# A change to a kernel

A Trainium2 kernel in Tile for eight cores. Each change is traced through the code before it is run; then its result is given, and at the end why.

## The inputs

From the reference program:

~~~python
D_MODEL = 1024
BATCH = 1
SEQ = 512
DEPTH = 1
D_RNN = D_MODEL
RNN_BLOCKS = 16
RNN_BLOCK_W = D_RNN // RNN_BLOCKS
CONV_W = 4
LRU_C = 8.0
HEAD_DIM = 64
N_Q_HEADS = D_MODEL // HEAD_DIM
N_KV_HEADS = 4
GQA_GROUP = N_Q_HEADS // N_KV_HEADS
WINDOW = 128
ATTN_BLOCK = WINDOW
ROPE_THETA = 10000.0
Q_W = N_Q_HEADS * HEAD_DIM
KV_W = N_KV_HEADS * HEAD_DIM
D_FF = 4 * D_MODEL
PLE_DIM = 256
NORM_EPS = 1e-6
IN_WIDTHS = [D_RNN, D_RNN, Q_W, KV_W, KV_W, D_MODEL, D_MODEL]
IN_TOTAL = int(sum(IN_WIDTHS))
SPLIT_IDX = [int(v) for v in np.cumsum(IN_WIDTHS)[:-1]]
kernel_name = 'hybrid_rglru_swa_sink_gated_block'
_drawn_inputs = setup_float32
def setup_float32(seed: int = 0) -> dict:
    key = jax.random.key(0)
    ks = jax.random.split(key, 24)
    f32 = jnp.float32
    L = DEPTH
    def nrm(k, shape, scale):
        return jax.random.normal(k, shape, f32) * scale
    u = jax.random.uniform(ks[10], (L, D_RNN), f32, minval=0.9, maxval=0.999)
    s_a = u ** (1.0 / LRU_C)
    lru_lambda = jnp.log(s_a) - jnp.log1p(-s_a)
    return {
        'x': nrm(ks[0], (BATCH, SEQ, D_MODEL), 1.0),
        'p': nrm(ks[1], (DEPTH, BATCH, SEQ, PLE_DIM), 1.0),
        'g_mix': 1.0 + nrm(ks[2], (L, D_MODEL), 0.02),
        'w_in': nrm(ks[3], (L, D_MODEL, IN_TOTAL), D_MODEL ** -0.5),
        'conv_w': nrm(ks[4], (L, CONV_W, D_RNN), CONV_W ** -0.5),
        'conv_b': nrm(ks[5], (L, D_RNN), 0.01),
        'w_rg': nrm(ks[6], (L, RNN_BLOCKS, RNN_BLOCK_W, RNN_BLOCK_W), RNN_BLOCK_W ** -0.5),
        'b_rg': nrm(ks[7], (L, D_RNN), 0.01),
        'w_ig': nrm(ks[8], (L, RNN_BLOCKS, RNN_BLOCK_W, RNN_BLOCK_W), RNN_BLOCK_W ** -0.5),
        'b_ig': nrm(ks[9], (L, D_RNN), 0.01),
        'lru_lambda': lru_lambda,
        'w_rnn_proj': nrm(ks[11], (L, D_RNN, D_MODEL), D_RNN ** -0.5),
        'q_gain': 1.0 + nrm(ks[12], (L, HEAD_DIM), 0.02),
        'k_gain': 1.0 + nrm(ks[13], (L, HEAD_DIM), 0.02),
        'sinks': nrm(ks[14], (L, N_Q_HEADS), 0.5),
        'w_attn_proj': nrm(ks[15], (L, Q_W, D_MODEL), Q_W ** -0.5),
        'w_out': nrm(ks[16], (L, D_MODEL, D_MODEL), D_MODEL ** -0.5),
        'g_mlp': 1.0 + nrm(ks[17], (L, D_MODEL), 0.02),
        'w_up': nrm(ks[18], (L, D_MODEL, D_FF), D_MODEL ** -0.5),
        'w_down': nrm(ks[19], (L, D_FF, D_MODEL), D_FF ** -0.5),
        'g_ple': 1.0 + nrm(ks[20], (L, D_MODEL), 0.02),
        'w_ple_gate': nrm(ks[21], (L, D_MODEL, D_MODEL), D_MODEL ** -0.5),
        'w_ple_proj': nrm(ks[22], (L, PLE_DIM, D_MODEL), PLE_DIM ** -0.5),
    }
def setup_float32(seed=0):
    import zlib
    import numpy as np
    out = dict(_drawn_inputs(seed))
    spreads = {}
    factors = {'g_mix': 7.687,
     'conv_b': 9.256,
     'b_rg': 57.987,
     'b_ig': 51.896,
     'q_gain': 8.0,
     'k_gain': 8.0,
     'sinks': 64.0,
     'g_mlp': 17.072,
     'g_ple': 200.0,
     'w_ple_gate': 29.144,
     'p': 8.0,
     'w_ple_proj': 8.0}
    for name, (base, spread) in spreads.items():
        noise = np.random.default_rng([zlib.crc32(name.encode()), seed]).standard_normal(out[name].shape)
        drawn = base * np.exp(spread * noise) if base else spread * noise
        out[name] = __import__('jax').numpy.asarray(drawn.astype(out[name].dtype))
    for name, factor in factors.items():
        out[name] = (out[name] * factor).astype(out[name].dtype)
    return out
def setup_inputs():
    return {k: jnp.asarray(v).astype(jnp.bfloat16) for k, v in setup_float32(0).items()}
~~~

## The kernel

This version passes the check below.

~~~python
import numpy as np
import concourse.bass as bass
import concourse.tile as tile
from concourse import mybir
from concourse.masks import make_identity
AF = mybir.ActivationFunctionType
ALU = mybir.AluOpType
AX = mybir.AxisListType
BF = mybir.dt.bfloat16
F32 = mybir.dt.float32
ALL = ("core_a", "core_b", "hbm")
GROUPS = [list(range(8))]
EPS = 1e-6
NEG = -1e30
def input_shard_spec():
    return {
        "x": (None, ALL, None),
        "conv_w": (None, None, ALL),
        "conv_b": (None, ALL),
        "w_rg": (None, ALL, None, None),
        "b_rg": (None, ALL),
        "w_ig": (None, ALL, None, None),
        "b_ig": (None, ALL),
        "lru_lambda": (None, ALL),
        "w_rnn_proj": (None, None, ALL),
        "sinks": (None, ALL),
        "w_attn_proj": (None, None, ALL),
        "w_out": (None, None, ALL),
        "g_mlp": (None, ALL),
        "w_up": (None, None, ALL),
        "w_down": (None, ALL, None),
        "g_ple": (None, ALL),
        "w_ple_gate": (None, None, ALL),
        "w_ple_proj": (None, None, ALL),
    }
def _tables():
    inv = 10000.0 ** (-np.arange(0, 64, 2, dtype=np.float32) / np.float32(64))
    ang = np.arange(512, dtype=np.float32)[:, None] * inv[None, :].astype(np.float32)
    c, s = np.cos(ang).astype(np.float32), np.sin(ang).astype(np.float32)
    both = np.stack([c.reshape(4, 128, 32), s.reshape(4, 128, 32)], 0)
    return np.ascontiguousarray(both.transpose(2, 0, 1, 3).reshape(128, 256))
def kernel(tc, ins, outs):
    nc = tc.nc
    out = outs[0]
    V, S, G, T = nc.vector, nc.scalar, nc.gpsimd, nc.tensor
    ET = mybir.EngineType
    table = nc.inline_tensor(_tables())
    with (
        tc.tile_pool(name="w", bufs=1) as wp,
        tc.tile_pool(name="ex", bufs=1) as xp,
        tc.tile_pool(name="sb", bufs=1) as sp,
        tc.tile_pool(name="tmp", bufs=2) as tp,
        tc.tile_pool(name="ps", bufs=1, space=bass.MemoryType.PSUM) as pp,
    ):
        ring = [0]
        def bank(name, b, shape=(128, 512), dt=F32):
            return pp.tile(list(shape), dt, name=name, tag=f"b{b}", bufs=1)
        def mm(name, shape=(128, 512), dt=F32):
            ring[0] += 1
            return bank(name, ring[0] % 6, shape, dt)
        def tps(name, shape=(128, 1024)):
            return pp.tile(list(shape), BF, name=name, tag="tp", bufs=2)
        def sb(name, shape, dt=F32):
            return sp.tile(list(shape), dt, name=name)
        xh = [xp.tile([128, 4, 8, 64], BF, name=f"xh{c}") for c in range(2)]
        xo = xp.tile([64, 8, 128], BF, name="xo")
        CH = tuple((128 * t, 128 * t + 128) for t in range(4))
        u_all, m_all, h_all = ([xp.tile([128, 8, hi - lo], BF, name=f"{n}_all{c}") for c, (lo, hi) in enumerate(CH)]
                               for n in "umh")
        o_all = [xp.tile([128, 8, 128], BF, name=f"o_all{t}") for t in range(4)]
        s1_all = [xp.tile([128, 8, 2], F32, name=f"s1_all{c}") for c in range(2)]
        d_all = [xp.tile([128, 8, 128], BF, name=f"d_all{t}") for t in range(4)]
        x2_all = [xp.tile([128, 8, 128], BF, name=f"x2_all{t}") for t in range(4)]
        s2_all = [xp.tile([128, 8, 1], F32, name=f"s2_all{t}") for t in range(4)]
        y_all = [xp.tile([128, 8, 128], BF, name=f"y_all{t}") for t in range(4)]
        shared = xh + [xo] + u_all + o_all + m_all + h_all + s1_all + d_all + x2_all + s2_all + y_all
        xs = sb("xs", (128, 512), BF)
        gmb = sb("gmb", (128, 512), BF)
        nc.sync.dma_start(out=xs[:], in_=ins["x"][0].rearrange("t (h c) -> h t c", h=2))
        nc.sync.dma_start(out=gmb[:], in_=ins["g_mix"][0].rearrange("(h c) -> h c", h=2).unsqueeze(1).broadcast_to([2, 64, 512]))
        pid = nc.scalar.partition_id()
        w_in = ins["w_in"][0]
        def cols(dst, start, n, eng):
            eng.dma_start(out=dst, in_=w_in[:, bass.ds(start, n)].rearrange("(k p) f -> p k f", p=128))
        wx, wg, wga, wgb = (wp.tile([128, 8, 128], BF, name=n) for n in ("wx", "wg", "wga", "wgb"))
        wqkv = wp.tile([128, 8, 256], BF, name="wqkv")
        cols(wx[:], pid * 128, 128, nc.scalar)
        cols(wqkv[:, :, 0:128], pid * 128 + 2048, 128, nc.scalar)
        wkv = w_in[:, 3072:3584].rearrange("(k p) (a f) -> p k a f", p=128, a=2)
        gain = sb("gain", (128, 2, 64), BF)
        nc.sync.dma_start(out=gain[:, 0, :], in_=ins["q_gain"][0:1, :].broadcast_to([128, 64]))
        nc.sync.dma_start(out=gain[:, 1, :], in_=ins["k_gain"][0:1, :].broadcast_to([128, 64]))
        tab = sb("tab", (128, 2, 4, 32))
        nc.sync.dma_start(out=tab[:].rearrange("p a t d -> p (a t d)"), in_=table[:, :])
        vec = sb("vec", (10, 128), BF)
        for i, n in enumerate(("g_mlp", "g_ple")):
            nc.sync.dma_start(out=vec[8 + i:9 + i, :], in_=ins[n][0:1, :])
        wgs = sb("wgs", (128, 2, 64), BF)
        sink_b = sb("sink_b", (128, 2), BF)
        xt = sb("xt", (64, 8, 128), BF)
        idb = sb("idb", (128, 128), BF)
        onec = sb("onec", (128, 1))
        pm = sb("pm", (128, 2, 64))
        mhalf = sb("mhalf", (128, 6))
        zero = sb("zero", (128, 128), BF)
        v_sb = sb("v_sb", (128, 4, 65), BF)
        V.memset(zero[:], 0.0)
        epsc = sb("epsc", (128, 1))
        V.memset(epsc[:], EPS)
        V.memset(mhalf[:], -0.5)
        V.memset(onec[:], 1.0)
        oneb = sb("oneb", (128, 1), BF)
        V.memset(oneb[:], 1.0)
        one8 = sb("one8", (128, 8))
        V.memset(one8[:], 1.0)
        V.memset(v_sb[:, :, 64:65], 1.0)
        with tc.collective(
            replica_groups=GROUPS, sems=len(shared), shared_outs=[a[:] for a in shared]
        ) as cc, tc.manual_schedule(engines={ET.PE, ET.Activation, ET.DVE, ET.Pool, ET.SP}):
            sem = dict(zip([a.name for a in shared], cc.sems))
            def exchange(dst, src, **pattern):
                inc = cc.remote_dma_broadcast_einops(dst[:], src, remote_sem=sem[dst.name], **pattern)
                cc.wait_inc(sem[dst.name], inc, acquire=[dst[:]])
            def gather(dst, src):
                exchange(dst, src, repeat="R p f -> S p R f")
            def a2a(dst, src):
                exchange(dst, src, rearrange="R p S f -> S p R f")
            make_identity(nc, idb[:])
            for i, n in enumerate(("conv_b", "b_rg", "b_ig", "lru_lambda")):
                G.dma_start(out=vec[i:i + 1, :], in_=ins[n][0:1, :])
            G.dma_start(out=vec[4:8, :], in_=ins["conv_w"][0])
            G.dma_start(out=wgs[:, 0, :], in_=ins["w_rg"][0].rearrange("b i j -> (b i) j"))
            G.dma_start(out=wgs[:, 1, :], in_=ins["w_ig"][0].rearrange("b i j -> (b i) j"))
            G.dma_start(out=sink_b[:], in_=ins["sinks"][0:1, :].broadcast_to([128, 2]))
            dum = sb("dum", (128, 1))
            S.activation(dum[:], onec[:], AF.Sqrt)
            wps = bank("warm", 5)
            def spin(n):
                w = wps
                for i in range(n):
                    T.matmul(w[:, 0:128], zero[:], zero[:], start=True, stop=True)
            ssx = sb("ssx", (128, 1))
            jx = tp.tile([128, 512], BF, name="jx", bufs=1)
            V.tensor_tensor_reduce(out=jx[:], in0=xs[:], in1=xs[:], scale=1.0, scalar=0.0,
                                   op0=ALU.mult, op1=ALU.add, accum_out=ssx[:])
            for h in range(2):
                hs = slice(64 * h, 64 * h + 64)
                V.tensor_copy(pm[hs, :, :], idb[hs, hs].unsqueeze(1).broadcast_to([64, 2, 64]))
            sxp = bank("sxp", 0, (128, 1))
            spin(12)
            T.matmul(sxp[:], pm[:].rearrange("p a b -> p (a b)"), ssx[:], start=True, stop=True)
            rx = sb("rx", (128, 1))
            S.activation(rx[:], sxp[:], AF.Sqrt, scale=1.0 / 1024, bias=epsc[:])
            V.reciprocal(rx[:], rx[:])
            spin(9)
            hx = sb("hx", (128, 512), BF)
            hxT = [sb(f"hxT{c}", (128, 4, 64), BF) for c in range(2)]
            for c in range(2):
                cs = slice(256 * c, 256 * c + 256)
                V.scalar_tensor_tensor(out=hx[:, cs], in0=xs[:, cs], scalar=rx[:], in1=gmb[:, cs],
                                       op0=ALU.mult, op1=ALU.mult)
            for c in range(2):
                hps = tps(f"hps{c}", (128, 256))
                for j in range(2):
                    T.transpose(hps[:, 128 * j:128 * j + 128], hx[:, 256 * c + 128 * j:256 * c + 128 * j + 128], idb[:])
                V.tensor_copy(hxT[c][:].rearrange("p a b -> p (a b)"), hps[:])
                exchange(xh[c], hxT[c][:], repeat="R p c t -> S p c R t")
            G.memset(wqkv[0:1, 0, 128:129], 0.0)
            pid2 = nc.sync.partition_id()
            for a in range(2):
                nc.sync.dma_start(out=wqkv[:, :, 128 + 64 * a:192 + 64 * a],
                                  in_=wkv[:, :, a, bass.ds((pid2 // 2) * 64, 64)])
            cols(wg[:], pid2 * 128 + 1024, 128, nc.sync)
            cols(wga[:], pid2 * 128 + 3584, 128, nc.sync)
            cols(wgb[:], pid2 * 128 + 4608, 128, nc.sync)
            nc.sync.dma_start(out=xt[:].rearrange("p s f -> p (s f)"), in_=ins["x"][0])
            p_sb = sb("p_sb", (128, 4, 256), BF)
            nc.sync.dma_start(out=p_sb[:], in_=ins["p"][0, 0].rearrange("(t p) f -> p t f", p=128))
            def load_w(name, key, n, k=8):
                w = wp.tile([128, k, n], BF, name=name)
                nc.sync.dma_start(out=w[:], in_=ins[key][0].rearrange("(k p) f -> p k f", p=128))
                return w
            wpp = load_w("wpp", "w_ple_proj", 128, 2)
            wrp = load_w("wrp", "w_rnn_proj", 128)
            wap = load_w("wap", "w_attn_proj", 128)
            wo = load_w("wo", "w_out", 128)
            wu = wp.tile([128, 8, 512], BF, name="wu")
            wu_in = ins["w_up"][0].rearrange("(k p) f -> p k f", p=128)
            def load_wu(k):
                nc.sync.dma_start(out=wu[:, 2 * k:2 * k + 2, :], in_=wu_in[:, 2 * k:2 * k + 2, :])
            load_wu(0)
            load_wu(1)
            load_wu(2)
            wd = wp.tile([128, 4, 1024], BF, name="wd")
            wd_in = ins["w_down"][0].rearrange("(k p) f -> p k f", p=128)
            wpg = wp.tile([128, 8, 128], BF, name="wpg")
            spin(10)
            hT = {}
            for c in range(2):
                for j in range(2):
                    for h in range(2):
                        hT[4 * h + 2 * c + j] = xh[c][:, 2 * j + h].rearrange("p r t -> p (r t)")
            KO = [0, 4, 1, 5, 2, 6, 3, 7]
            vps = tps("vps", (128, 10))
            T.transpose(vps[:], vec[:], idb[0:10, 0:10])
            spin(10)
            cv = sb("cv", (128, 10))
            sp_ = sb("sp_", (128, 1))
            hb = sb("hb", (128, 2))
            c8 = sb("c8", (128, 1))
            gq = sb("gq", (128, 2, 64))
            V.tensor_scalar(out=gq[:, 0, :], in0=gain[:, 0, :], scalar1=0.125, scalar2=None, op0=ALU.mult)
            V.tensor_copy(gq[:, 1, :], gain[:, 1, :])
            gn = sb("gn", (128, 2, 32))
            V.tensor_scalar(out=gn[:], in0=gq[:, :, 32:64], scalar1=-1.0, scalar2=None, op0=ALU.mult)
            rc = sb("rc", (128, 4, 3, 64))
            rs = sb("rs", (128, 4, 3, 64))
            for h, g in ((0, 0), (1, 0), (2, 1)):
                bc = [128, 4, 32]
                V.tensor_mul(rc[:, :, h, 0:32], tab[:, 0], gq[:, g:g + 1, 0:32].broadcast_to(bc))
                V.tensor_mul(rc[:, :, h, 32:64], tab[:, 0], gq[:, g:g + 1, 32:64].broadcast_to(bc))
                V.tensor_mul(rs[:, :, h, 0:32], tab[:, 1], gn[:, g:g + 1, :].broadcast_to(bc))
                V.tensor_mul(rs[:, :, h, 32:64], tab[:, 1], gq[:, g:g + 1, 0:32].broadcast_to(bc))
                if h == 0:
                    V.tensor_copy(cv[:], vps[:])
                    V.tensor_scalar(out=hb[:], in0=cv[:, 1:3], scalar1=0.5, scalar2=None, op0=ALU.mult)
                    S.activation(sp_[:], cv[:, 3:4], AF.Softplus, scale=-1.0)
                    S.activation(dum[:], sp_[:], AF.Tanh)
            V.tensor_scalar(out=c8[:], in0=sp_[:], scalar1=-8.0, scalar2=None, op0=ALU.mult)
            sink = sb("sink", (128, 2, 2))
            nsink = sb("nsink", (128, 2, 2))
            V.tensor_copy(sink[:], sink_b[:].unsqueeze(1).broadcast_to([128, 2, 2]))
            V.tensor_scalar(out=nsink[:], in0=sink[:], scalar1=-1.0, scalar2=None, op0=ALU.mult)
            id2 = sb("id2", (64, 64), BF)
            V.tensor_scalar(out=id2[:], in0=idb[0:64, 0:64], scalar1=2.0, scalar2=None, op0=ALU.mult)
            gh = sb("gh", (128, 1))
            V.tensor_scalar(out=gh[:], in0=cv[:, 8:9], scalar1=0.5, scalar2=None, op0=ALU.mult)
            wrg, wig = sb("wrg", (128, 128), BF), sb("wig", (128, 128), BF)
            for w, i in ((wrg, 0), (wig, 1)):
                G.memset(w[:], 0.0)
                for b in range(2):
                    G.tensor_copy(w[64 * b:64 * b + 64, 64 * b:64 * b + 64], wgs[64 * b:64 * b + 64, i, :])
            mask = sb("mask", (128, 2, 128))
            G.memset(mask[:], 0.0)
            G.affine_select(out=mask[:, 0, :], in_=mask[:, 0, :], compare_op=ALU.is_ge, fill=NEG, base=-1,
                            pattern=[[1, 128]], channel_multiplier=-1)
            G.affine_select(out=mask[:, 1, :], in_=mask[:, 1, :], compare_op=ALU.is_ge, fill=NEG, base=0,
                            pattern=[[-1, 128]], channel_multiplier=1)
            def z_part(ps, w, ks):
                for k in ks:
                    T.matmul(ps[:], w[:, k, :], hT[k], start=(k == KO[0]), stop=(k == KO[-1]))
            qps_ = [bank(f"qkv{i}", 1 + i, (128, 2, 256)) for i in range(2)]
            def qkv_mm(p, i, ks):
                t = 2 * p + i
                for k in ks:
                    T.matmul(qps_[p][:, i, :], hT[k][:, t * 128:(t + 1) * 128], wqkv[:, k, :],
                             start=(i == 0 and k == KO[0]), stop=(i == 1 and k == KO[-1]))
            zx = bank("zx", 0)
            z_part(zx, wx, KO[:4])
            z_part(zx, wx, KO[4:])
            for lo in (0, 128):
                for t in range(2):
                    for k in KO:
                        T.matmul(qps_[0][:, t, lo:lo + 128], hT[k][:, t * 128:(t + 1) * 128], wqkv[:, k, lo:lo + 128],
                                 start=(lo == 0 and t == 0 and k == KO[0]), stop=(lo == 128 and t == 1 and k == KO[-1]))
            qkv_mm(1, 0, KO)
            xc = sb("xc", (128, 512))
            S.activation(xc[:], zx[:], AF.Identity, scale=cv[:, 7:8], bias=cv[:, 0:1])
            xcb = sb("xcb", (128, 512), BF)
            for d in range(1, 4):
                dst = xc if d < 3 else xcb
                V.scalar_tensor_tensor(out=dst[:, d:512], in0=zx[:, 0:512 - d], scalar=cv[:, 7 - d:8 - d],
                                       in1=xc[:, d:512], op0=ALU.mult, op1=ALU.add)
                if d == 2:
                    G.tensor_copy(xcb[:, 0:3], xc[:, 0:3])
            qT = sb("qT", (128, 4, 128), BF)
            kT = sb("kT", (128, 4, 128), BF)
            rq_, ro_ = {}, {}
            def qk_square(p):
                ps = qps_[p]
                sq = tp.tile([128, 6, 64], F32, name="sq")
                S.activation(sq[:].rearrange("p (a b) d -> p a (b d)", a=2), ps[:, :, 0:192], AF.Square)
                return sq
            def v_copy(p):
                S.activation(v_sb[:, 2 * p:2 * p + 2, 0:64], qps_[p][:, :, 192:256], AF.Copy)
            def qk_sum(p, sq):
                ss = tp.tile([128, 6], F32, name="ss")
                V.tensor_reduce(out=ss[:], in_=sq[:], axis=AX.X, op=ALU.add)
                rq = tp.tile([128, 2, 3], F32, name="rq")
                rq_[p] = rq
                ss_[p] = ss
                if p == 0:
                    k_rstd(0)
            ss_ = {}
            def k_rstd(p):
                rq, ss = rq_[p], ss_[p]
                rf = rq[:].rearrange("p a b -> p (a b)")
                G.tensor_scalar(out=rf, in0=ss[:], scalar1=1.0 / 64, scalar2=EPS, op0=ALU.mult, op1=ALU.add)
                G.tensor_tensor(out=rq[:, :, 2], in0=rq[:, :, 2], in1=mhalf[:, 0:2], op=ALU.pow)
            def q_rstd(p):
                rq = rq_[p]
                G.tensor_tensor(out=rq[:, :, 0:2], in0=rq[:, :, 0:2],
                                in1=mhalf[:, 0:4].rearrange("p (a b) -> p a b", a=2), op=ALU.pow)
            def rope_t1(p):
                t1 = tp.tile([128, 2, 3, 64], F32, name="t1")
                t2 = tp.tile([128, 2, 3, 64], F32, name="t2")
                qr = tp.tile([128, 2, 3, 64], BF, name="qr")
                ro_[p] = (t1, t2, qr)
                V.tensor_mul(t1[:], qps_[p][:, :, 0:192].rearrange("p t (h d) -> p t h d", h=3),
                             rc[:, 2 * p:2 * p + 2])
            def rope_t2(p, halves=(0, 1)):
                t1, t2, qr = ro_[p]
                ps = qps_[p][:, :, 0:192].rearrange("p t (h d) -> p t h d", h=3)
                ts_ = slice(2 * p, 2 * p + 2)
                for a in halves:
                    lo, hi = 32 * a, 32 - 32 * a
                    V.tensor_mul(t2[:, :, :, lo:lo + 32], ps[:, :, :, hi:hi + 32], rs[:, ts_, :, lo:lo + 32])
            def q_add(p):
                t1, t2, qr = ro_[p]
                V.tensor_add(qr[:, :, 0:2, :], t1[:, :, 0:2, :], t2[:, :, 0:2, :])
            def k_scale(p):
                t1, t2, qr = ro_[p]
                G.tensor_add(t1[:, :, 2, :], t1[:, :, 2, :], t2[:, :, 2, :])
                G.tensor_mul(qr[:, :, 2, :], t1[:, :, 2, :], rq_[p][:, :, 2:3].broadcast_to([128, 2, 64]))
            def q_T(p):
                t1, t2, qr = ro_[p]
                qps = tps(f"qps{p}", (128, 2, 128))
                for i in range(2):
                    T.transpose(qps[:, i, :], qr[:, i, 0:2, :].rearrange("p h d -> p (h d)"), idb[:])
                kq_[p] = [(qT, qps)]
            def k_T(p):
                t1, t2, qr = ro_[p]
                kps = tps(f"kps{p}", (128, 2, 128))
                for i in range(2):
                    for h in range(2):
                        T.transpose(kps[64 * h:64 * h + 64, i, :], qr[:, i, 2, :], idb[:])
                kq_[p].append((kT, kps))
            kq_ = {}
            def kq_copy(p, which=(0, 1)):
                for w in which:
                    dst, src = kq_[p][w]
                    V.tensor_copy(dst[:, 2 * p:2 * p + 2, :], src[:])
            s_, pb_, es_ = {}, {}, {}
            def scores(c):
                s_[c] = [bank(f"sps{c}{h}", ((0, 1), (1, 4))[c][h], (128, 2, 256)) for h in range(2)]
                for i in range(2):
                    n = 2 * c + i
                    for h in range(2):
                        hs = slice(64 * h, 64 * h + 64)
                        sps = s_[c][h]
                        if n == 0:
                            T.matmul(sps[:, 0, 128:256], qT[hs, 0, :], kT[hs, 0, :], start=True, stop=True)
                        else:
                            T.matmul(sps[:, i, :], qT[hs, n, :], kT[hs, n - 1:n + 1, :].rearrange("p a b -> p (a b)"),
                                     start=True, stop=True)
            mx_, pb_, pT_s = {}, {}, {}
            def max_i(c, i, heads=(0, 1)):
                if i == 0 and 0 in heads:
                    mx_[c] = tuple(tp.tile([128, 2, 2], F32, name=n) for n in ("mx", "nm", "ea")) + (
                        tp.tile([128, 2, 2, 256], F32, name="sv"),)
                    pb_[c] = tp.tile([128, 2, 2, 256], BF, name="pb")
                    pT_s[c] = tp.tile([128, 2, 2, 2, 128], BF, name="pT")
                mx, nm, ea, sv = mx_[c]
                for h in heads:
                    lo = 128 if 2 * c + i == 0 else 0
                    V.tensor_tensor_reduce(out=sv[:, i, h, lo:256], in0=s_[c][h][:, i, lo:256],
                                           in1=mask[:].rearrange("p a b -> p (a b)")[:, lo:256],
                                           scale=1.0, scalar=NEG, op0=ALU.add, op1=ALU.max,
                                           accum_out=mx[:, i, h:h + 1])
            def max_fin(c, i, fill=None):
                mx, nm, ea, sv = mx_[c]
                V.scalar_tensor_tensor(out=nm[:, i], in0=mx[:, i], scalar=-1.0, in1=rq_[c][:, i, 0:2],
                                       op0=ALU.mult, op1=ALU.mult)
                if fill:
                    fill()
                V.tensor_tensor(out=nm[:, i], in0=nm[:, i], in1=nsink[:, i], op=ALU.min)
            def ea_add(c, i):
                mx, nm, ea, sv = mx_[c]
                V.tensor_add(ea[:, i], nm[:, i], sink[:, i])
            def exps(c, i):
                mx, nm, ea, sv = mx_[c]
                for h in range(2):
                    lo = 128 if 2 * c + i == 0 else 0
                    S.activation(pb_[c][:, i, h, lo:256], sv[:, i, h, lo:256], AF.Exp, bias=nm[:, i, h:h + 1],
                                 scale=rq_[c][:, i, h:h + 1])
                S.activation(ea[:, i], ea[:, i], AF.Exp)
            o_sb = [sb(f"o_sb{t}", (128, 128), BF) for t in range(4)]
            pps_ = {}
            def p_T_mm(c, i):
                lo = 1 if 2 * c + i == 0 else 0
                pps = tps(f"pps{c}{i}", (128, 2, 2, 128))
                for h in range(2):
                    for a in range(lo, 2):
                        T.transpose(pps[:, h, a, :], pb_[c][:, i, h, a * 128:(a + 1) * 128], idb[:])
                pps_[c, i] = pps
            def p_T(c, i):
                lo = 1 if 2 * c + i == 0 else 0
                V.tensor_copy(pT_s[c][:, i, :, lo:2, :], pps_[c, i][:, :, lo:2, :])
            ops_ = {}
            def pv_mm(c, i):
                pT = pT_s[c]
                if i == 0:
                    ops_[c] = bank("ops0", 0, (128, 2, 2, 65)) if c == 0 else bank("ops1", 5, (128, 2, 2, 65))
                n = 2 * c + i
                for h in range(2):
                    for a in range(1 if n == 0 else 0, 2):
                        T.matmul(ops_[c][:, i, h, :], pT[:, i, h, a, :], v_sb[:, n - 1 + a, :],
                                 start=(a == 1 if n == 0 else a == 0), stop=(a == 1))
            ot_, otp_ = {}, {}
            def pv_out(c, i, fill=(None, None)):
                ops, ea = ops_[c], mx_[c][2]
                den = tp.tile([128, 2], F32, name="den")
                V.tensor_add(den[:], ops[:, i, :, 64], ea[:, i])
                if fill[0]:
                    fill[0]()
                V.reciprocal(den[:], den[:])
                if fill[1]:
                    fill[1]()
                ot = tp.tile([128, 2, 64], BF, name="ot")
                V.tensor_mul(ot[:], ops[:, i, :, 0:64], den[:].unsqueeze(2).broadcast_to([128, 2, 64]))
                ot_[c, i] = ot
            def o_T_mm(c, i):
                otp = tps(f"otp{c}{i}", (128, 128))
                T.transpose(otp[:], ot_[c, i][:].rearrange("p h d -> p (h d)"), idb[:])
                otp_[c, i] = otp
            def o_T(c, i):
                t = 2 * c + i
                V.tensor_copy(o_sb[t][:], otp_[c, i][:])
                gather(o_all[t], o_sb[t][:])
            eh = sb("eh", (128, 4, 128))
            def embed():
                pT_ = sb("pT_", (128, 2, 512), BF)
                ps = tps("ptp", (128, 2, 512))
                for k in range(2):
                    for t in range(4):
                        T.transpose(ps[:, k, t * 128:(t + 1) * 128], p_sb[:, t, k * 128:(k + 1) * 128], idb[:])
                return pT_, ps
            def embed_b():
                eps_ = mm("eps")
                for t in range(4):
                    for k in range(2):
                        T.matmul(eps_[:, t * 128:(t + 1) * 128], pT_[:, k, t * 128:(t + 1) * 128], wpp[:, k, :],
                                 start=(k == 0), stop=(k == 1))
                S.activation(eh[:].rearrange("p t c -> p (t c)"), eps_[:], AF.Copy, scale=0.5)
            sq0 = qk_square(0)
            v_copy(0)
            gr, gi = bank("gr", 3), bank("gi", 4)
            T.matmul(gr[:], wrg[:], xcb[:], start=True, stop=True)
            T.matmul(gi[:], wig[:], xcb[:], start=True, stop=True)
            qkv_mm(1, 1, KO)
            qk_sum(0, sq0)
            thr, thi = sb("thr", (128, 512)), sb("thi", (128, 512))
            S.activation(thr[:], gr[:], AF.Tanh, bias=hb[:, 0:1], scale=0.5)
            a2 = sb("a2", (128, 512))
            S.activation(a2[:], thr[:], AF.Exp, bias=c8[:], scale=c8[:])
            hm = thr
            av = sb("av", (128, 512))
            hc8 = sb("hc8", (128, 1))
            V.tensor_scalar(out=hc8[:], in0=c8[:], scalar1=0.5, scalar2=None, op0=ALU.mult)
            S.activation(av[:], thr[:], AF.Exp, bias=hc8[:], scale=hc8[:])
            bt = thi
            zg = bank("zg", 5)
            rope_t1(0)
            rope_t2(0)
            q_add(0)
            k_scale(0)
            q_T(0)
            rope_t1(1)
            kq_copy(0, (0,))
            V.tensor_scalar(out=hm[:], in0=a2[:], scalar1=1.0, scalar2=-1e-30, op0=ALU.subtract, op1=ALU.min)
            z_part(zg, wg, KO[:1])
            k_T(0)
            kq_copy(0, (1,))
            q_rstd(0)
            z_part(zg, wg, KO[1:3])
            scores(0)
            z_part(zg, wg, KO[3:])
            sq1_ = qk_square(1)
            S.activation(hm[:], hm[:], AF.Sqrt, scale=-0.25)
            S.activation(dum[:], onec[:], AF.Exp)
            qk_sum(1, sq1_)
            k_rstd(1)
            q_rstd(1)
            max_i(0, 0)
            rope_t2(1, (0,))
            max_fin(0, 0, lambda: rope_t2(1, (1,)))
            ea_add(0, 0)
            k_scale(1)
            exps(0, 0)
            max_i(0, 1)
            max_fin(0, 1, lambda: q_add(1))
            ea_add(0, 1)
            V.tensor_copy(v_sb[:, 2:4, 0:64], qps_[1][:, :, 192:256])
            zga, zgb = bank("zga", 3), bank("zgb", 2)
            z_part(zga, wga, KO[:7])
            p_T_mm(0, 0)
            p_T(0, 0)
            z_part(zga, wga, KO[7:])
            gl = sb("gl", (128, 512))
            hr = xc
            u_sb = sb("u_sb", (128, 512), BF)
            sga, sgb = sb("sga", (128, 512)), sb("sgb", (128, 512))
            def half(c):
                return slice(256 * c, 256 * c + 256)
            def gelu_sq(c):
                S.activation(gl[:, half(c)], zg[:, half(c)], AF.Square, scale=float(np.sqrt(0.044715)))
            def gelu_in(c):
                V.scalar_tensor_tensor(out=gl[:, half(c)], in0=gl[:, half(c)], scalar=1.0, in1=zg[:, half(c)],
                                       op0=ALU.add, op1=ALU.mult)
            def gelu_tanh(c):
                S.activation(gl[:, half(c)], gl[:, half(c)], AF.Tanh, scale=float(np.sqrt(2 / np.pi)))
            def in_gate(c):
                S.activation(thi[:, half(c)], gi[:, half(c)], AF.Tanh, bias=hb[:, 1:2], scale=0.5)
            def merge_gate(c):
                S.activation(sgb[:, half(c)], zgb[:, half(c)], AF.Tanh, scale=0.5)
                S.activation(sga[:, half(c)], zga[:, half(c)], AF.Tanh, scale=0.5)
            def bt_in(c):
                V.scalar_tensor_tensor(out=bt[:, half(c)], in0=thi[:, half(c)], scalar=1.0, in1=xcb[:, half(c)],
                                       op0=ALU.add, op1=ALU.mult)
            def bt_mul(lo, hi, eng=V):
                eng.tensor_mul(bt[:, lo:hi], bt[:, lo:hi], hm[:, lo:hi])
            def lru_out(lo, hi):
                V.tensor_tensor_scan(hr[:, lo:hi], av[:, lo:hi], bt[:, lo:hi], hr[:, lo - 1:lo] if lo else 0.0,
                                     op0=ALU.mult, op1=ALU.add)
            def u_out(c):
                cs = slice(*CH[c])
                V.scalar_tensor_tensor(out=u_sb[:, cs], in0=gl[:, cs], scalar=0.5, in1=hr[:, cs], op0=ALU.mult, op1=ALU.mult)
            def u_send(c):
                gather(u_all[c], u_sb[:, CH[c][0]:CH[c][1]])
            gelu_sq(0)
            in_gate(0)
            pv_mm(0, 0)
            z_part(zgb, wgb, KO[:2])
            gelu_in(0)
            gelu_tanh(0)
            exps(0, 1)
            gelu_sq(1)
            in_gate(1)
            pv_out(0, 0, (lambda: bt_in(0), lambda: bt_mul(0, 128)))
            lru_out(0, 128)
            o_T_mm(0, 0)
            z_part(zgb, wgb, KO[2:])
            gelu_in(0)
            o_T(0, 0)
            u_out(0)
            u_send(0)
            a2a(xo, xt[:])
            G.memset(wu[0:1, 6, 0:1], 0.0)
            load_wu(3)
            merge_gate(0)
            bt_mul(128, 256)
            p_T_mm(0, 1)
            p_T(0, 1)
            gelu_in(1)
            gelu_tanh(1)
            merge_gate(1)
            pv_mm(0, 1)
            q_T(1)
            k_T(1)
            pv_out(0, 1, (lambda: kq_copy(1, (0,)), lambda: kq_copy(1, (1,))))
            lru_out(128, 256)
            u_out(1)
            u_send(1)
            o_T_mm(0, 1)
            o_T(0, 1)
            gelu_in(1)
            def spinb(b, n):
                w = bank("spin", b)
                for i in range(n):
                    T.matmul(w[:, 0:128], zero[:], zero[:], start=True, stop=True)
            def spin_tp(n):
                w = pp.tile([128, 512], F32, name="spin_tp", tag="tp", bufs=2)
                for i in range(n):
                    T.matmul(w[:, 0:128], zero[:], zero[:], start=True, stop=True)
            x1ps_ = {}
            m1_, m2_ = {}, {}
            def yb_mm(t):
                yb = bank("yb", (5, 0)[t], (128, 128)) if t < 2 else mm(f"yb{t}", (128, 128))
                for r in range(8):
                    T.matmul(yb[:], wap[:, r, :], o_all[t][:, r, :], start=(r == 0), stop=(r == 7))
                m2 = sb(f"m2{t}", (128, 128))
                V.scalar_tensor_tensor(out=m2[:], in0=sgb[:, t * 128:t * 128 + 128], scalar=1.0, in1=yb[:],
                                       op0=ALU.add, op1=ALU.mult)
                m2_[t] = m2
            def ya_mm(c):
                lo, hi = CH[c]
                ya = bank(f"ya{c}", (0, 5)[c], (128, hi - lo)) if c < 2 else mm(f"ya{c}", (128, 128))
                for r in range(8):
                    T.matmul(ya[:], wrp[:, r, :], u_all[c][:, r, :], start=(r == 0), stop=(r == 7))
                m1 = sb(f"m1{c}", (128, hi - lo))
                V.scalar_tensor_tensor(out=m1[:], in0=sga[:, lo:hi], scalar=1.0, in1=ya[:],
                                       op0=ALU.add, op1=ALU.mult)
                m1_[c] = m1
            def merge(c):
                lo, hi = CH[c]
                mg = sb(f"mg{c}", (128, hi - lo), BF)
                V.tensor_add(mg[:], m1_[c][:], m2_[c][:])
                gather(m_all[c], mg[:])
            def x1_id(c):
                lo, hi = CH[c]
                ps = bank(f"x1ps{c}", 3 - c, (128, hi - lo)) if c < 2 else mm(f"x1ps{c}", (128, 128))
                for i in range((hi - lo) // 64):
                    T.matmul(ps[:, i * 64:(i + 1) * 64], xo[:, lo // 64 + i, :], id2[:], start=(i == 0), stop=False)
                x1ps_[c] = ps
            x1b = sb("x1b", (128, 512), BF)
            sq1 = sb("sq1", (128, 512), BF)
            def out_proj(c):
                lo, hi = CH[c]
                ps = x1ps_[c]
                for r in range(8):
                    T.matmul(ps[:], wo[:, r, :], m_all[c][:, r, :], start=False, stop=(r == 7))
                hg = sb(f"hg{c}", (128, hi - lo), BF)
                if c == 1:
                    V.tensor_scalar(out=hg[:], in0=ps[:], scalar1=gh[:], scalar2=None, op0=ALU.mult)
                else:
                    S.activation(hg[:], ps[:], AF.Copy, scale=gh[:])
                gather(h_all[c], hg[:])
            def x1_keep(c):
                lo, hi = CH[c]
                V.tensor_scalar(out=x1b[:, lo:hi], in0=x1ps_[c][:], scalar1=0.5, scalar2=None, op0=ALU.mult)
                S.activation(sq1[:, lo:hi], x1ps_[c][:], AF.Square, scale=0.5)
            def stats1(c):
                stp = mm(f"stp{c}", (128, 2))
                for i in range(2):
                    T.matmul(stp[:, i:i + 1], sq1[:, (2 * c + i) * 128:(2 * c + i + 1) * 128], oneb[:], start=True, stop=True)
                st = tp.tile([128, 2], F32, name="st")
                V.tensor_copy(st[:], stp[:])
                gather(s1_all[c], st[:])
            ff_ = [tp.tile([128, 4, 256], BF, name="ff") for c in range(2)]
            def up(c, ms):
                lo, hi = CH[c]
                ff = ff_[lo // 256]
                for m in ms:
                    ups = mm(f"ups{c}{m}", (128, hi - lo))
                    for r in range(8):
                        T.matmul(ups[:], wu[:, r, m * 128:(m + 1) * 128], h_all[c][:, r, :],
                                 start=(r == 0), stop=(r == 7))
                    rl = tp.tile([128, 256], F32, name="rl")
                    S.activation(rl[:, 0:hi - lo], ups[:], AF.Relu)
                    V.scalar_tensor_tensor(out=ff[:, m, lo % 256:lo % 256 + hi - lo], in0=ups[:], scalar=0.0,
                                           in1=rl[:, 0:hi - lo], op0=ALU.max, op1=ALU.mult)
            def rstd1(c):
                r1 = tp.tile([128, 2], F32, name="r1")
                V.tensor_reduce(out=r1[:], in_=s1_all[c][:].rearrange("p r t -> p t r"), axis=AX.X, op=ALU.add)
                V.tensor_scalar(out=r1[:], in0=r1[:], scalar1=1.0 / 1024, scalar2=EPS, op0=ALU.mult, op1=ALU.add)
                V.reciprocal(r1[:], r1[:])
                return r1
            def down(t, r1, mid=()):
                i = t % 2
                ff = ff_[t // 2]
                dsb = tp.tile([128, 8, 128], BF, name="dsb")
                df = dsb[:].rearrange("p s f -> p (s f)")
                for lo, hi in ((0, 512), (512, 1024)) if t < 3 else ((0, 512), (512, 768), (768, 896), (896, 1024)):
                    if lo and mid:
                        mid.pop(0)()
                    dps = mm(f"dps{t}{lo}", (128, hi - lo))
                    for m in range(4):
                        T.matmul(dps[:], ff[:, m, i * 128:(i + 1) * 128], wd[:, m, lo:hi],
                                 start=(m == 0), stop=(m == 3))
                    if lo == 0 or hi in (768, 896):
                        S.activation(df[:, lo:hi], dps[:], AF.Copy, scale=r1[:, i:i + 1])
                    else:
                        V.tensor_scalar(out=df[:, lo:hi], in0=dps[:], scalar1=r1[:, i:i + 1], scalar2=None,
                                        op0=ALU.mult)
                a2a(d_all[t], dsb[:])
            x2k_, xx_, gps_, r2_ = {}, {}, {}, {}
            dp_ = {}
            def pair(t, eng):
                dp = tp.tile([128, 4, 128], BF, name="dp")
                eng.tensor_tensor(out=dp[:], in0=d_all[t][:, 0:4, :], in1=d_all[t][:, 4:8, :], op=ALU.add)
                dp_[t] = (dp, 4)
            def quad(t, eng):
                dq = tp.tile([128, 2, 128], BF, name="dq")
                eng.tensor_tensor(out=dq[:], in0=dp_[t][0][:, 0:2, :], in1=dp_[t][0][:, 2:4, :], op=ALU.add)
                dp_[t] = (dq, 2)
            def sum_mm(t):
                ts_ = slice(t * 128, (t + 1) * 128)
                d, n = dp_[t] if t in dp_ else (d_all[t], 8)
                xx = mm(f"xx{t}", (128, 128))
                T.matmul(xx[:], idb[:], x1b[:, ts_], start=True, stop=False)
                for r in range(n):
                    T.matmul(xx[:], d[:, r, :], idb[:], start=False, stop=(r == n - 1))
                xy = mm(f"xy{t}", (128, 128))
                T.matmul(xy[:], x1b[:, ts_], idb[:], start=True, stop=False)
                for r in range(n):
                    T.matmul(xy[:], idb[:], d[:, r, :], start=False, stop=(r == n - 1))
                xx_[t] = (xx, xy)
            def sum_out(t):
                xx, xy = xx_[t]
                x2g = tp.tile([128, 128], BF, name="x2g")
                V.tensor_scalar(out=x2g[:], in0=xx[:], scalar1=cv[:, 9:10], scalar2=None, op0=ALU.mult)
                gather(x2_all[t], x2g[:])
                jk = tp.tile([128, 128], F32, name="jk")
                st2 = tp.tile([128, 1], F32, name="st2")
                S.activation(jk[:], xy[:], AF.Square, accum_out=st2[:])
                gather(s2_all[t], st2[:])
            def keep(t):
                x2k = tp.tile([128, 128], F32, name="x2k", bufs=4)
                V.tensor_copy(x2k[:], xx_[t][1][:])
                x2k_[t] = x2k
            def gate_mm(t):
                gps = mm(f"gps{t}", (128, 128))
                for r in range(8):
                    T.matmul(gps[:], x2_all[t][:, r, :], wpg[:, r, :], start=(r == 0), stop=(r == 7))
                gps_[t] = gps
            def rstd2(t):
                r2 = tp.tile([128, 1], F32, name="r2", bufs=4)
                j2 = tp.tile([128, 8], F32, name="j2")
                V.tensor_tensor_reduce(out=j2[:], in0=s2_all[t][:].rearrange("p r t -> p (r t)"), in1=one8[:],
                                       scale=4.0 / 1024, scalar=4.0 * EPS, op0=ALU.mult, op1=ALU.add,
                                       accum_out=r2[:])
                G.tensor_tensor(out=r2[:], in0=r2[:], in1=mhalf[:, 0:1], op=ALU.pow)
                r2_[t] = r2
            th_ = {}
            def gate_th(t):
                th = tp.tile([128, 128], F32, name="th")
                S.activation(th[:], gps_[t][:], AF.Tanh, scale=r2_[t][:])
                th_[t] = th
            def gate_out(t):
                th = th_[t]
                V.scalar_tensor_tensor(out=th[:], in0=th[:], scalar=1.0, in1=eh[:, t, :], op0=ALU.add, op1=ALU.mult)
                yo = tp.tile([128, 128], BF, name="yo")
                V.tensor_add(yo[:], th[:], x2k_[t][:])
                gather(y_all[t], yo[:])
            def store(t, eng=nc.sync):
                eng.dma_start(out=out[0, t * 128:(t + 1) * 128, :],
                                  in_=y_all[t][:].rearrange("p r f -> p (r f)"))
            yb_mm(0)
            scores(1)
            max_i(1, 0, (0,))
            ya_mm(0)
            merge(0)
            max_i(1, 0, (1,))
            bt_in(1)
            bt_mul(256, 512, G)
            x1_id(0)
            spin_tp(6)
            ya_mm(1)
            x1_id(1)
            G.memset(wd[0:1, 0, 0:1], 0.0)
            nc.sync.dma_start(out=wd[:, :, 0:512], in_=wd_in[:, :, 0:512])
            max_fin(1, 0)
            ea_add(1, 0)
            exps(1, 0)
            yb_mm(1)
            merge(1)
            max_i(1, 1)
            max_fin(1, 1)
            ea_add(1, 1)
            spin_tp(8)
            out_proj(0)
            exps(1, 1)
            p_T_mm(1, 0)
            p_T(1, 0)
            lru_out(256, 512)
            pT_, ptp = embed()
            pv_mm(1, 0)
            spin_tp(4)
            out_proj(1)
            p_T_mm(1, 1)
            pv_out(1, 0, (lambda: u_out(2), lambda: u_out(3)))
            p_T(1, 1)
            o_T_mm(1, 0)
            u_send(2)
            u_send(3)
            o_T(1, 0)
            S.activation(pT_[:], ptp[:], AF.Copy)
            x1_keep(0)
            x1_keep(1)
            up(0, range(1))
            pv_mm(1, 1)
            pv_out(1, 1)
            up(0, range(1, 2))
            o_T_mm(1, 1)
            o_T(1, 1)
            G.memset(wd[0:1, 0, 512:513], 0.0)
            nc.sync.dma_start(out=wd[:, :, 512:1024], in_=wd_in[:, :, 512:1024])
            embed_b()
            up(0, range(2, 3))
            stats1(0)
            up(0, range(3, 4))
            up(1, range(2))
            ya_mm(2)
            ya_mm(3)
            up(1, range(2, 4))
            yb_mm(2)
            merge(2)
            yb_mm(3)
            merge(3)
            G.memset(wpg[0:1, 0, 0:1], 0.0)
            nc.sync.dma_start(out=wpg[:], in_=ins["w_ple_gate"][0].rearrange("(k p) f -> p k f", p=128))
            r10 = rstd1(0)
            down(0, r10)
            x1_id(2)
            out_proj(2)
            x1_id(3)
            out_proj(3)
            x1_keep(2)
            x1_keep(3)
            down(1, r10)
            stats1(1)
            pair(0, V)
            quad(0, V)
            up(2, range(4))
            r11 = rstd1(1)
            sum_mm(0)
            sum_out(0)
            keep(0)
            pair(1, V)
            quad(1, V)
            down(2, r11)
            sum_mm(1)
            sum_out(1)
            keep(1)
            up(3, range(2))
            rstd2(0)
            gate_mm(0)
            gate_th(0)
            pair(2, V)
            quad(2, V)
            rstd2(1)
            up(3, range(2, 4))
            gate_out(0)
            gate_mm(1)
            gate_th(1)
            def mid3():
                sum_mm(2)
                sum_out(2)
                gate_out(1)
            down(3, r11, [mid3])
            keep(2)
            rstd2(2)
            gate_mm(2)
            gate_th(2)
            spin_tp(8)
            store(0, nc.scalar)
            sum_mm(3)
            sum_out(3)
            gate_out(2)
            store(1)
            spin_tp(10)
            keep(3)
            rstd2(3)
            gate_mm(3)
            gate_th(3)
            gate_out(3)
            store(2)
            store(3)
~~~

## The check

Each version is built for the chip and then run in the instruction-level simulator with its race detector on. The run must end, and the outputs must be finite and agree with the reference within bounds. A version can fail by a data race, a semaphore race, a deadlock, NaN or inf, wrong values, a read of memory that it has not written, or a refusal by the build. The simulator fills memory that was never written with NaN and refuses most reads of bytes that still belong to an earlier tile. Tile gives a tile its slot at its first write; tiles of one tag take their slots in the order in which the code first writes them, while other ready work may be reordered; a deadlock over slots is found when the kernel is built.

## Change 1, to the kernel above

~~~diff
--- before.py
+++ after.py
@@ -342,7 +342,7 @@
                     V.tensor_copy(dst[:, 2 * p:2 * p + 2, :], src[:])
             s_, pb_, es_ = {}, {}, {}
             def scores(c):
-                s_[c] = [bank(f"sps{c}{h}", ((0, 1), (1, 4))[c][h], (128, 2, 256)) for h in range(2)]
+                s_[c] = [bank(f"sps{c}{h}", ((0, 1), (5, 4))[c][h], (128, 2, 256)) for h in range(2)]
                 for i in range(2):
                     n = 2 * c + i
                     for h in range(2):
@@ -400,7 +400,7 @@
             def pv_mm(c, i):
                 pT = pT_s[c]
                 if i == 0:
-                    ops_[c] = bank("ops0", 0, (128, 2, 2, 65)) if c == 0 else bank("ops1", 5, (128, 2, 2, 65))
+                    ops_[c] = bank("ops0", 0, (128, 2, 2, 65)) if c == 0 else bank("ops1", 0, (128, 2, 2, 65))
                 n = 2 * c + i
                 for h in range(2):
                     for a in range(1 if n == 0 else 0, 2):
@@ -530,39 +530,39 @@
             gelu_sq(0)
             in_gate(0)
             pv_mm(0, 0)
-            z_part(zgb, wgb, KO[:2])
+            z_part(zgb, wgb, KO[:4])
             gelu_in(0)
             gelu_tanh(0)
             exps(0, 1)
+            pv_out(0, 0, (lambda: bt_in(0), lambda: bt_mul(0, 128)))
+            gelu_in(0)
             gelu_sq(1)
             in_gate(1)
-            pv_out(0, 0, (lambda: bt_in(0), lambda: bt_mul(0, 128)))
             lru_out(0, 128)
             o_T_mm(0, 0)
-            z_part(zgb, wgb, KO[2:])
-            gelu_in(0)
             o_T(0, 0)
             u_out(0)
             u_send(0)
             a2a(xo, xt[:])
             G.memset(wu[0:1, 6, 0:1], 0.0)
             load_wu(3)
+            p_T_mm(0, 1)
+            z_part(zgb, wgb, KO[4:])
+            gelu_in(1)
+            p_T(0, 1)
+            gelu_tanh(1)
+            bt_mul(128, 256)
             merge_gate(0)
-            bt_mul(128, 256)
-            p_T_mm(0, 1)
-            p_T(0, 1)
-            gelu_in(1)
-            gelu_tanh(1)
             merge_gate(1)
             pv_mm(0, 1)
             q_T(1)
             k_T(1)
-            pv_out(0, 1, (lambda: kq_copy(1, (0,)), lambda: kq_copy(1, (1,))))
-            lru_out(128, 256)
+            pv_out(0, 1, (lambda: lru_out(128, 256), lambda: kq_copy(1, (0,))))
             u_out(1)
             u_send(1)
             o_T_mm(0, 1)
             o_T(0, 1)
+            kq_copy(1, (1,))
             gelu_in(1)
             def spinb(b, n):
                 w = bank("spin", b)
@@ -575,7 +575,7 @@
             x1ps_ = {}
             m1_, m2_ = {}, {}
             def yb_mm(t):
-                yb = bank("yb", (5, 0)[t], (128, 128)) if t < 2 else mm(f"yb{t}", (128, 128))
+                yb = bank("yb", (1, 0)[t], (128, 128)) if t < 2 else mm(f"yb{t}", (128, 128))
                 for r in range(8):
                     T.matmul(yb[:], wap[:, r, :], o_all[t][:, r, :], start=(r == 0), stop=(r == 7))
                 m2 = sb(f"m2{t}", (128, 128))
@@ -584,7 +584,7 @@
                 m2_[t] = m2
             def ya_mm(c):
                 lo, hi = CH[c]
-                ya = bank(f"ya{c}", (0, 5)[c], (128, hi - lo)) if c < 2 else mm(f"ya{c}", (128, 128))
+                ya = bank(f"ya{c}", (0, 1)[c], (128, hi - lo)) if c < 2 else mm(f"ya{c}", (128, 128))
                 for r in range(8):
                     T.matmul(ya[:], wrp[:, r, :], u_all[c][:, r, :], start=(r == 0), stop=(r == 7))
                 m1 = sb(f"m1{c}", (128, hi - lo))
@@ -727,47 +727,47 @@
                                   in_=y_all[t][:].rearrange("p r f -> p (r f)"))
             yb_mm(0)
             scores(1)
-            max_i(1, 0, (0,))
+            spin_tp(2)
             ya_mm(0)
             merge(0)
-            max_i(1, 0, (1,))
-            bt_in(1)
-            bt_mul(256, 512, G)
-            x1_id(0)
-            spin_tp(6)
-            ya_mm(1)
-            x1_id(1)
             G.memset(wd[0:1, 0, 0:1], 0.0)
             nc.sync.dma_start(out=wd[:, :, 0:512], in_=wd_in[:, :, 0:512])
+            max_i(1, 0)
+            x1_id(0)
+            x1_id(1)
+            spin_tp(4)
+            ya_mm(1)
             max_fin(1, 0)
             ea_add(1, 0)
             exps(1, 0)
             yb_mm(1)
             merge(1)
-            max_i(1, 1)
+            spin_tp(4)
+            max_i(1, 1, (0,))
+            out_proj(0)
+            max_i(1, 1, (1,))
+            bt_in(1)
+            bt_mul(256, 512, G)
             max_fin(1, 1)
             ea_add(1, 1)
-            spin_tp(8)
-            out_proj(0)
             exps(1, 1)
             p_T_mm(1, 0)
             p_T(1, 0)
             lru_out(256, 512)
             pT_, ptp = embed()
             pv_mm(1, 0)
-            spin_tp(4)
             out_proj(1)
             p_T_mm(1, 1)
             pv_out(1, 0, (lambda: u_out(2), lambda: u_out(3)))
             p_T(1, 1)
-            o_T_mm(1, 0)
             u_send(2)
             u_send(3)
+            up(0, range(1))
+            o_T_mm(1, 0)
             o_T(1, 0)
             S.activation(pT_[:], ptp[:], AF.Copy)
             x1_keep(0)
             x1_keep(1)
-            up(0, range(1))
             pv_mm(1, 1)
             pv_out(1, 1)
             up(0, range(1, 2))
~~~

### Trace

1. The diff in order.
- `scores(1)`: head 0 moves from tag b1 to b5, head 1 stays in b4.
- `ops1`: b5 to b0.
- Gate section: zgb splits 4+4 instead of 2+6. `pv_out(0, 0)` and the second `gelu_in(0)` move ahead of `gelu_sq(1)`/`in_gate(1)`. `p_T_mm(0, 1)`, `gelu_in(1)`, `p_T(0, 1)`, `gelu_tanh(1)`, `bt_mul(128, 256)` and `merge_gate` are reordered. `lru_out(128, 256)` becomes a fill, and `kq_copy(1, (1,))` goes behind `o_T(0, 1)`.
- `yb0`: b5 to b1. `ya1`: b5 to b1.
- Tail: the spins become 2, 4 and 4; the last `spin_tp(4)` goes. `max_i`, `x1_id`, `bt_in(1)`, the Pool `bt_mul` and the wd memset/load move. `up(0, range(1))` goes ahead of `o_T_mm(1, 0)`.

2. Tag b1, in order of first write: qkv0, sps01, yb0, ya1, then the first ring tile. `ring[0]` starts at 0 and the first `mm()` in both orders is `ups00`, so 1 % 6 = b1. sps01 is last read by `max_i(0, 1)`, before yb0. yb0 is read by the m2 instruction inside `yb_mm(0)`, before `ya_mm(1)`. ya1 is read by the m1 instruction inside `ya_mm(1)`, before `up(0, range(1))`. Each earlier tile's last accessor precedes the next first write.

3. Tag b5: warm, zg, sps10, then `stp0` (ring call 5: ups00 b1, ups01 b2, eps b3, ups02 b4, stp0 b5). Does `scores(1)` write b5 while zg is still wanted? The last reader of zg is the second `gelu_in(1)`, which stands just after `kq_copy(1, (1,))` and before `yb_mm(0)` and `scores(1)`. zg is therefore finished with. sps10 is last read by `max_i(1, 1, (0,))`, well before `stats1(0)`.

4. Tag b0: zx, sps00, ops0, ya0, yb1, ops1, ups03 (ring call 6). ops0 is last read by the final multiply of `pv_out(0, 1)`, before `ya_mm(0)`. ya0 is read inside `ya_mm(0)`, yb1 inside `yb_mm(1)`, and `pv_mm(1, 0)` comes after both. ops1 is read by `pv_out(1, 1)`, and `up(0, range(3, 4))` is later. No cycle is possible here.

5. Tags b4, b2, b3. gi in b4 is last read by `in_gate(1)`, before `scores(1)`; sps11 is last read by `max_i(1, 1, (1,))`, before ups02. zga (b3) and zgb (b2) are read by both `merge_gate` calls, before `x1_id(0)` on b3 and `x1_id(1)` on b2. ups01 on b2 and eps on b3 come after `x1_keep(0)`/`x1_keep(1)`, which still stand ahead of them.

6. Tag "tp", two slots, in the new order: pps00, otp00, pps01, qps1, kps1, otp01, spin, spin, spin, pps10, ptp, pps11, otp10, otp11. The suspicious place is otp01, because kps1 is now released only after `o_T(0, 1)`. qps1 is read by `kq_copy(1, (0,))`, the second fill of `pv_out(0, 1)`, which precedes the multiply that makes `ot`. So otp01 has qps1's slot while kps1 holds the other. `o_T(0, 1)` then reads otp01, and `kq_copy(1, (1,))` reads kps1. Nothing asks for a third slot before that; `spin_tp(2)` is later.

7. ptp is held until `S.activation(pT_[:], ptp[:], AF.Copy)`, which stands after `o_T_mm(1, 0)`. Two live tiles are allowed: pps10 is released by `p_T(1, 0)`, so pps11 uses its slot; pps11 is released by `p_T(1, 1)`, so otp10 uses it again. Does the moved `up(0, range(1))` close a loop? Its Relu on ScalarE precedes the ptp copy, and it needs `h_all[0]` and b1. `h_all[0]` comes from `out_proj(0)` on every core, emitted far earlier and depending on neither otp10 nor ptp. There is no loop.

8. GELU chain. Half 0: `gelu_sq(0)`, `gelu_in(0)`, `gelu_tanh(0)`, `pv_out(0, 0)`, `gelu_in(0)`, then `u_out(0)`: the second product follows the tanh. Half 1: `gelu_sq(1)`, `gelu_in(1)`, `gelu_tanh(1)`, then the last `gelu_in(1)` after `u_out(1)`. Does `u_out(1)` read an unfinished half? `CH[1]` is 128..256, inside half 0, which is complete. `u_out(2)`, at 256..384, is in the tail.

9. LRU chain. `bt_in(0)` overwrites thi[0:256] after `in_gate(0)`; `in_gate(1)` writes thi[256:512], which is disjoint. `lru_out(0, 128)` follows `bt_mul(0, 128)`; `bt_mul(128, 256)` stands before `pv_out(0, 1)`, whose first fill is `lru_out(128, 256)`, seeded by hr[:, 127:128]. For half 1, `bt_in(1)`, the Pool `bt_mul(256, 512, G)` and `lru_out(256, 512)` keep that order. Pool now reaches the multiply behind the h_all[0] send, which needs `out_proj(0)` and its ScalarE copy; ahead of that copy ScalarE has `exps(1, 0)`, fed by `max_fin(1, 0)`. None of these needs bt[256:512], so Pool is not blocked for ever.

10. Attention operands. `scores(1)` reads qT[2:4] and kT[1:4]; both `kq_copy(1, …)` calls precede it, the late one included. `p_T_mm(0, 1)` reads pb after `exps(0, 1)`; `pv_mm(0, 1)` follows `p_T(0, 1)`. `max_i(1, 0)` with both heads allocates mx, sv, pb and pT; `max_i(1, 1, (0,))` and `(1,)` have i = 1 and allocate nothing. `max_fin(1, 1)` follows both heads.

11. Accumulation. zgb has start at KO[0] in the first call and stop at KO[7] in the second; the matmuls between use tp banks. By the Trainium skill's PSUM page a start clears the bits of its whole bank in the written quadrants, so sharing matters: b2 holds zgb alone here, and x1ps0/x1ps1 have b3 and b2 to themselves from `x1_id` through `out_proj`. In `scores(1)` the two halves of a bank are single start/stop matmuls on disjoint columns, so clearing bits loses nothing. The same page warns against different row tiles writing one bank at once: head 0 (rows 0-63) goes to b5, head 1 (rows 64-127) to b4, still distinct.

12. The wd memset on Pool and the load on SP move ahead of `max_i(1, 0)` as a pair, memset first; both write wd, so Tile orders them, and the first reader, `down(0, r10)`, is far later. No new operand form appears, and Pool touches SBUF only.

13. Weighing. The riskiest new access is `scores(1)` writing b5 over zg; the final `gelu_in(1)` ahead of `yb_mm(0)` closes it. The next is otp01 with kps1 still live, closed by `kq_copy(1, (0,))` inside `pv_out(0, 1)`. No failure followed from any step; the forecast is a pass.

Verdict before the run: it passes the check (chance of passing: 90 in 100).

### Result

The version passed the check.

## Why change 1 passed

A near version deadlocked:

~~~text
concourse.bass_interp.DeadlockException: Deadlock detected!
Tile ups00_794 (needed by I-795, InstMatmult from kernel.py::636) is waiting for a slot of tag 'b1' of pool 'ps' (bufs=1); all of that tag's slots are held by ops1_760.
If the tiles on a line above must be live at the same time, raise bufs= for their tag or give some of them another tag.
Core 0, ins I-796, InstMatmult from kernel.py::636 deadlocked waiting for instruction I-795, InstMatmult from kernel.py::636 to start in instruction I-796
Core 0, ins I-797, InstMatmult from kernel.py::636 deadlocked waiting for instruction I-796, InstMatmult from kernel.py::636 to start in instruction I-797
[cut]
~~~

From that version to this one:

~~~diff
--- before.py
+++ after.py
@@ -401,5 +401,5 @@
                 pT = pT_s[c]
                 if i == 0:
-                    ops_[c] = bank("ops0", 0, (128, 2, 2, 65)) if c == 0 else bank("ops1", 1, (128, 2, 2, 65))
+                    ops_[c] = bank("ops0", 0, (128, 2, 2, 65)) if c == 0 else bank("ops1", 0, (128, 2, 2, 65))
                 n = 2 * c + i
                 for h in range(2):
~~~

The easiest place to break was the bank of `ops1`. Its tile is first written by `pv_mm(1, 0)` and last read by `pv_out(1, 1)`. The change moves `up(0, range(1))` from after `x1_keep(1)` to before `o_T_mm(1, 0)`, but both places lie between `pv_mm(1, 0)` and `pv_mm(1, 1)`, so that call falls inside that lifetime before and after the move, and its Relu and `V.scalar_tensor_tensor` readers do too. `ups00` is the first `mm()` tile: `ring[0]` becomes 1 and `ring[0] % 6` gives b1.

The near version put `ops1` on b1. There `ups00` must wait for `ops1` to be released, while `pv_mm(1, 1)`, a later write to that same `ops1`, stands behind `up(0, range(1))` in TensorE's manual order. The message shows this: `ups00_794` waits for b1, held by `ops1_760`. Tile's build refuses that cycle, so no program results.

With `bank("ops1", 0, (128, 2, 2, 65))` the tile takes b0. Its predecessor there, `yb1`, is read inside `yb_mm(1)`, before `pv_mm(1, 0)`. Its successor, `ups03` (ring call 6, 6 % 6 = 0), comes after `pv_out(1, 1)`. Tag b1 then holds qkv0, sps01, yb0, ya1, ups00, each with its last reader ahead of the next first write. In the kernel before the change, `ops1` sat on b5, away from `ups00`.

The deciding rule, one live tile in a `bufs=1` tag under a fixed engine order, comes from the code and the message.

The trace in hindsight. The forecast was right. Steps 2 and 4 decided it: step 2 places `ups00` on b1 with ya1 already read, and step 4 keeps `ops1` on b0 until `pv_out(1, 1)`, ahead of `ups03`.

Step 7 tested the moved `up(0, range(1))` for a loop through ptp and otp10 and listed its needs as `h_all[0]` and b1. It did not say that the call runs inside `ops1`'s lifetime, as it already did before the move, which is what the near version tripped over once `ops1` was on b1; the tag lists of steps 2 and 4 cover it all the same.

Recounted ring calls give ups00 b1, ups01 b2, eps b3, ups02 b4, stp0 b5, ups03 b0. Step 4's list for b0 leaves out `sxp`, the first tile there, which the `rx` activation reads before `zx` is written; this changes nothing. The result settles the doubts over zg on b5 and over otp01 beside kps1 for the build and simulator; a chip run is not run.

To carry over. When a change gives a tile another one-slot PSUM tag, or moves a call that takes a tile from a rotating one, under a manual schedule, compute which tag each call gets and check that no earlier tile of that tag still has accesses behind the call on any engine.
